# A change to a kernel

A Trainium2 kernel in raw Bass. Each change is traced through the code before it is run; then its result is given, and at the end why.

## The inputs

From the reference program:

~~~python
D_MODEL = 2048
BATCH = 1
SEQ = 256
DEPTH = 1
A_HEADS = 8
A_KV_HEADS = 2
A_HEAD_DIM = 128
IDX_HEADS = 16
IDX_DIM = 64
TOPK_MAX = 256
M_HEADS = 8
M_Q_LORA = 512
M_KV_LORA = 256
M_NOPE = 128
M_ROPE = 64
M_V = 128
D_FF = 5632
CONV_W = 3
ROPE_THETA = 500000.0
ROT_FRACTION = 4
EPS = 1e-6
Q_BLOCK = 128
N_ADA = 6
IN_SIZES = (A_HEADS * A_HEAD_DIM, A_KV_HEADS * A_HEAD_DIM, A_KV_HEADS * A_HEAD_DIM,
            IDX_HEADS * IDX_DIM, IDX_DIM, IDX_HEADS,
            M_Q_LORA, M_KV_LORA, M_ROPE,
            D_MODEL, D_MODEL)
IN_DIM = sum(IN_SIZES)
IDX_W_SCALE = (IDX_HEADS * IDX_DIM) ** -0.5
N_MIXERS = 3
GRID_W = 64
BRANCH_W = D_MODEL
NORM_EPS = 1e-6
POOL_WINDOWS = (2, 4, 8, 16)
N_POOL_GROUPS = 4
POOL_GROUP_DIM = BRANCH_W // N_POOL_GROUPS
GLA_HEADS = 4
GLA_KEY_W = D_MODEL // 2
GLA_VAL_W = BRANCH_W
GLA_DK = GLA_KEY_W // GLA_HEADS
GLA_DV = GLA_VAL_W // GLA_HEADS
GLA_LOWRANK = 16
GLA_TAU = 16.0
GLA_CHUNK = 64
ATTN_HEAD_DIM = 128
ATTN_KV_HEADS = 4
def setup_inputs(seed=0):
    out = dict(first_inputs(seed))
    for name, value in second_inputs(seed + 1).items():
        if name != "x":
            out[name + "_2"] = value
    return out
def setup_inputs(seed=0):
    import zlib
    import numpy as np
    out = dict(_drawn_inputs(seed))
    spreads = {}
    factors = {'g_attn': 8.0,
     'g_ffn': 8.0,
     'b_ada': 5.739,
     'g_qa': 8.0,
     'g_ka': 8.0,
     'g_mq_lat': 8.0,
     'g_mkv_lat': 8.0,
     'g_qm': 8.0,
     'g_km': 8.0,
     'b_conv': 33.552,
     'b_mod_2': 19.59,
     'pool_scale_2': 25.824}
    for name, (base, spread) in spreads.items():
        noise = np.random.default_rng([zlib.crc32(name.encode()), seed]).standard_normal(out[name].shape)
        drawn = base * np.exp(spread * noise) if base else spread * noise
        out[name] = jnp.asarray(drawn.astype(out[name].dtype))
    for name, factor in factors.items():
        out[name] = (out[name] * factor).astype(out[name].dtype)
    return out
~~~

## The kernel

This version passes the check below. Parts that the changes do not touch are left out, as marked.

~~~python
from contextlib import ExitStack
import numpy as np
import concourse.bass as bass
from concourse import mybir
F32 = mybir.dt.float32
F32R = mybir.dt.float32r
I32 = mybir.dt.int32
ALU = mybir.AluOpType
ACT = mybir.ActivationFunctionType
AX = mybir.AxisListType.X
P = 128
D = 2048
S = 256
TOK = S // P
NC = 512
RAW, RING = 8, 4
D_FF = 5632
H, HD, ROT = 8, 128, 32
# ... lines 19 to 34 left out
C_QA, C_KA, C_QI, C_KI, C_MQ, C_MKV, C_GATE = 0, 1024, 1536, 2560, 2640, 3152, 3472
PHASES = {}
# ... lines 37 to 41 left out
    PHASES[_name] = (_t, _c, _n, _k)
# ... lines 43 to 48 left out
SH_A, SC_A, SH_F, GT_A, SC_F, GT_F, SH_2, SC_2, GT_2 = range(9)
# ... lines 50 to 55 left out
def summed(r):
    return ("cols", COLS.index(r) + 1) if r in COLS else ("rows", 2 * ROWS.index(r) + 2)
class Order:
    def __init__(self, eng, sem):
        self.eng, self.sem, self.base, self.n = eng, sem, 0, 0
    def link(self, ins):
        self.n += 1
        ins.then_inc(self.sem, 1)
        self.eng.wait_ge(self.sem, self.base + self.n)
# ... lines 65 to 70 left out
def build(nc, A, out):
    ctx = ExitStack()
    with ctx:
# ... lines 74 to 80 left out
        sa_hi = sb("sa_hi", [P, 16, S], F32R)
        sa_lo = sb("sa_lo", [P, 16, S], F32R)
# ... lines 83 to 86 left out
        ident = sb("ident", [P, P])
        ones = sb("ones", [P, P])
# ... lines 89 to 92 left out
        gate_a = sb("gate_a", [P, 16])
# ... lines 94 to 145 left out
        sb_hi = sb("sb_hi", [P, 16, S], F32R)
        sb_lo = sb("sb_lo", [P, 16, S], F32R)
# ... lines 148 to 153 left out
        M = [ctx.enter_context(nc.psum_tensor(f"misc{a}", [P, NC], F32)) for a in range(4)]
        gates_dram = nc.dram_tensor("gates_dram", (8, P, TOK, NC), F32, kind="Internal").ap()
        raw_landed = [sem(f"raw_landed{i}") for i in range(RAW)]
        hi_ready, lo_ready, tile_used, chunk_evac = sem("hi_ready"), sem("lo_ready"), sem("tile_used"), sem("chunk_evac")
        ada_landed = [sem(f"ada_landed{i}") for i in range(2)]
        start_landed = [sem(f"start_landed{i}") for i in range(4)]
        ada_used, cols_summed, rows_summed, mod_ready, gt_ready = (sem(n) for n in (
# ... lines 161 to 171 left out
        A_staged, A_turned, A_qT, A_logits, A_maxed, A_probs, A_pT, A_pT_evac, A_o, A_o_evac, A_v = (sem("A_" + n) for n in (
# ... lines 173 to 177 left out
        spread_ready, gate_spread = sem("spread_ready"), sem("gate_spread")
        gate_loaded = [sem(f"gate_loaded{i}") for i in range(2)]
        o_hi, o_lo, res_landed, bias_landed = sem("o_hi"), sem("o_lo"), sem("res_landed"), sem("bias_landed")
        m_ready, m_turned, m_hi, m_lo, x_updated = (sem(n) for n in ("m_ready", "m_turned", "m_hi", "m_lo", "x_updated"))
# ... lines 182 to 195 left out
        oTA = pq[:, :, :].rearrange("p (h t) d -> p h (t d)", t=TOK)
# ... lines 197 to 199 left out
        gv2 = gv[:, :, :].rearrange("p a n -> p (a n)").rearrange("p (t n) -> p t n", t=TOK)
# ... lines 201 to 206 left out
        def _(sp):
# ... lines 208 to 215 left out
            sp.dma_start(ident[:, :], A["identity"]).then_inc(vec_landed, 16)
# ... lines 217 to 233 left out
            cols = [None, C_QI, C_QI + NC, C_MQ, C_KA, C_QA, C_QA + NC]
# ... lines 235 to 244 left out
            for c in range(4):
                lo = min(2 * MD * c, 8 * MD - NC)
                for k in range(2):
                    tile_in(t, 0, W["w_mq_up"][:, 2 * k:2 * k + 2, lo:lo + NC])
                    t += 1
            for c in range(4):
                tile_in(t, 0, W["w_mkv_up"][:, 0:2, c * NC:(c + 1) * NC])
                t += 1
            def cut(w, j, c, base=0, first=0):
                return w[:, first + 2 * j:first + 2 * j + 2, bass.ds(c * NC + base, NC)]
            def stream(name, w, base=0, first=0):
                t0, _, n, k = PHASES[name]
                assert k == 8
                with sp.Fori(0, n) as i:
# ... lines 259 to 261 left out
            with sp.Fori(0, 4) as i:
                for j in range(8):
                    tile_in(PHASES["proj"][0] + j, i * 8, cut(W["w_pa"] if j < 4 else W["w_pb"], j % 4, i))
            stream("wo", W["w_o"])
            for part, pairs in enumerate(PAIRS):
                with sp.Fori(0, pairs) as i:
                    for j in range(16):
                        tile_in(PHASES[f"up{part}"][0] + j, i * 16,
                                cut(W["w_up"], j % 8, i, 4 * part * NC + (D_FF if j >= 8 else 0)))
# ... lines 271 to 273 left out
            for c in range(4):
                for j in range(6):
                    tile_in(t, 0, W["w_down"][:, 32 + 2 * j:34 + 2 * j, c * NC:(c + 1) * NC])
                    t += 1
            with sp.Fori(0, 4) as i:
# ... lines 279 to 281 left out
            for n in range(4):
                for j in range(8):
                    tile_in(t, 0, W["pool_w_in_2"][:, 2 * j:2 * j + 2, D + n * NC:D + (n + 1) * NC])
# ... lines 285 to 294 left out
        def _(pool):
            nc.gpsimd.memset(ones[:, :], 1.0).then_inc(ones_ready, 1)
            def ada_in(n, off=0):
                src, reg = REGION_SRC[n // 16]
                if n >= 34:
                    pool.wait_ge(ada_used, n - 1 + off)
                tile = ada_src[src][:, bass.ds(off + n % 16, 1), reg * D:(reg + 1) * D].rearrange("p a n -> p (a n)")
                pool.dma_start(ada_ring[:, n % 2, :], tile).then_inc(ada_landed[n % 2], 16)
            ada_in(32)
            ada_in(33)
# ... lines 305 to 308 left out
                pool.dma_start(gains[:, col:col + n], A[name].broadcast_to([P, n])).then_inc(att_landed, 16)
                col += n
            pool.dma_start(posf[:, 0, :].bitcast(I32), A["positions"].rearrange("a (t p) -> p (a t)", p=P),
                           allow_slow_non_contiguous=True).then_inc(att_landed, 16)
            pool.dma_start(tabs[:, 1, 0, :], A["inv_freq"].broadcast_to([P, 56])).then_inc(att_landed, 16)
            for n in range(34, 48):
                ada_in(n)
# ... lines 316 to 324 stand in the diff
            pool.dma_start(U[:, 1, :, :], gates_dram[4]).then_inc(gate_loaded[1], 16)
            pool.dma_start(gt[:, :], A["b_ada"][:, 2 * D:3 * D].broadcast_to([P, D])).then_inc(bias_landed, 16)
            pool.dma_start(X[:, :, :], xv).then_inc(res_landed, 16)
# ... lines 328 to 339 stand in the diff
                with pool.Fori(0, 8) as i:
                    for j in range(2):
                        ada_in(16 * r + j, i * 2)
            pool.wait_ge(f_lo, sum(PAIRS))
            pool.dma_start(cv[:, :, :], A["pool_matrix"]).then_inc(pmat_landed, 16)
            pool.wait_ge(x_updated, 16)
            pool.dma_start(gt[:, :], A["b_mod_2"][:, 2 * D:3 * D].broadcast_to([P, D])).then_inc(bias_landed, 16)
# ... lines 347 to 349 left out
        def _(act):
            def split(tb, off=0):
                if tb >= TILES:
                    return
                act.wait_ge(raw_landed[tb % RAW], 16 * (tb // RAW + 2) + off * 2)
                if tb >= RING:
                    act.wait_ge(tile_used, tb - RING + 1 + off)
                nc.scalar.copy(whi[:, tb % RING, :, :], raw[:, tb % RAW, :, :]).then_inc(hi_ready, 1)
# ... lines 358 to 363 left out
            def norm_hi(tmpv, hi, k0, npair):
                for b in range(npair):
                    act.wait_ge(nrm_evac, pairs[0] + 1)
                    nc.scalar.copy(hi[:, k0 + 2 * b:k0 + 2 * b + 2, :].rearrange("p a n -> p (a n)"),
                                   tmpv[:, pairs[0] % 2, :]).then_inc(nrm_hi, 1)
                    pairs[0] += 1
            def chunk_of(name, c, i=0, per=1):
                t0, c0, _, k = PHASES[name]
                act.wait_ge(tile_used, i * (per * k) + (t0 + (c + 1) * k))
# ... lines 373 to 384 left out
            norm_hi(start_tmp, sa_hi, 0, 8)
# ... lines 386 to 422 left out
            for b in range(4):
                act.wait_ge(qi_turned, b + 1)
                nc.scalar.copy(qiT[:, 2 * b:2 * b + 2, :].rearrange("p a n -> p (a n)"), M[b][:, :]).then_inc(qi_evac, 1)
            ahead(33)
            act.wait_ge(qi_turned, 5)
            nc.scalar.copy(kiT[:, :], M[0][:, 0:S]).then_inc(qi_evac, 1)
# ... lines 429 to 432 left out
            nc.scalar.copy(warm[:, :], rstd[:, 0:1]).then_inc(xsq_done, 1)
# ... lines 434 to 468 left out
            for c in range(4):
                ahead(t0 + 2 * c + 2 + RING)
                if c == 1:
                    act.wait_ge(k_turned, 1)
                    nc.scalar.copy(kT[:, :, :].rearrange("p a n -> p (a n)"), M[0][:, :]).then_inc(k_evac, 1)
# ... lines 474 to 499 left out
            nc.scalar.copy(warm[:, :], hstat[:, 0, 52:53]).then_inc(hs_ready, 1)
# ... lines 501 to 503 left out
            def gates_out(c, i):
                _, c0, _, _ = PHASES["gate"]
# ... lines 506 to 519 left out
            def o_out(oT, h, ready, bank, done):
                act.wait_ge(ready, h + 1)
                nc.scalar.copy(oT[:, bass.ds(h, 1), 0:S].rearrange("p a n -> p (a n)"), bank[:, 0:S]).then_inc(done, 1)
            with act.Fori(0, 2) as i:
                nc.scalar.copy(vA[:, :, :], pkv[:, :, bass.ds(i * HD + 256, HD)]).then_inc(A_v, 1)
                for c in range(2):
                    tb, off, h = PHASES["gate"][0] + 8 * c + RING, i * 16, i * 4 + 2 * c
                    split(tb, off)
                    for s in range(2):
                        split(tb + 1 + s, off)
                        act.wait_ge(A_turned, h + s + 1)
                        nc.scalar.copy(qTA[:, s, :], M[0][:, s * S:(s + 1) * S]).then_inc(A_qT, 1)
# ... lines 532 to 535 left out
                    nc.scalar.copy(pTA[:, 0, :], M[3][:, 0:384]).then_inc(A_pT_evac, 1)
                    exps(prA, 1, h + 1, A_maxed, A_exp)
                    split(tb + 5, off)
                    o_out(oTA, h, A_o, M[1], A_o_evac)
                    split(tb + 6, off)
                    act.wait_ge(A_pT, h + 2)
                    nc.scalar.copy(pTA[:, 1, :], M[0][:, 0:384]).then_inc(A_pT_evac, 1)
                    split(tb + 7, off)
                    o_out(oTA, h + 1, A_o, M[2], A_o_evac)
                    gates_out(c, i)
            with act.Fori(0, 2) as i:
                for c in range(2):
                    tb, off, h = PHASES["gate"][0] + 32 + 8 * c + RING, i * 16, i * 4 + 2 * c
                    nc.scalar.copy(vB[:, :, :, :].rearrange("p s t d -> p (s t) d"), mkv[:, bass.ds(h * 2, 4), NOPE:NOPE + MV]).then_inc(B_v, 1)
# ... lines 550 to 552 left out
                    nc.scalar.copy(nT[:, 0, :, :].rearrange("p a n -> p (a n)"), M[0][:, :]).then_inc(B_nT, 1)
# ... lines 554 to 556 left out
                    nc.scalar.copy(nT[:, 1, :, :].rearrange("p a n -> p (a n)"), M[2][:, :]).then_inc(B_nT, 1)
# ... lines 558 to 561 left out
                    nc.scalar.copy(pTB[:, 0, :], M[0][:, 0:384]).then_inc(B_pT_evac, 1)
                    exps(prB, 1, h + 1, B_maxed, B_exp)
                    split(tb + 6, off)
                    o_out(oTB, h, B_o, M[1], B_o_evac)
                    act.wait_ge(B_pT, h + 2)
                    nc.scalar.copy(pTB[:, 1, :], M[2][:, 0:384]).then_inc(B_pT_evac, 1)
                    split(tb + 7, off)
                    o_out(oTB, h + 1, B_o, M[3], B_o_evac)
# ... lines 570 to 577 stand in the diff
                    act.wait_ge(m_turned, n * 2 + (q + 1))
                    nc.scalar.copy(sb_hi[:, bass.ds(n * 4 + 2 * q, 2), :], bank2(M[q])).then_inc(m_hi, 1)
            t0 = PHASES["proj"][0] + RING
            for j in range(8):
                split(t0 + j)
            with act.Fori(0, 3) as i:
                for j in range(8):
# ... lines 585 to 606 stand in the diff
                for q in range(2):
                    act.wait_ge(u_turned, pg * 4 + (2 * side + q + 1))
                    for b in range(2):
                        col = pg * 4 + (44 * side + 2 * q + b)
                        last = nc.scalar.activation(cv[:, 4 * side + 2 * q + b, :], M[2 * side + q][:, b * S:(b + 1) * S],
                                                    ACT.Identity, bias=cvec[:, 3, bass.ds(col, 1)], scale=cvec[:, 2, bass.ds(col, 1)])
                last.then_inc(cv_based, 1)
            def ffn_hi(pg, pl):
                act.wait_ge(gv_ready, pg + 1)
                nc.scalar.copy(sb_hi[:, bass.ds(pl * 4, 4), :], gv[:, :, :]).then_inc(f_hi, 1)
            def up_pair(part, i, shift, first):
# ... lines 618 to 632 left out
                for t in range(TOK):
                    last = nc.scalar.copy(U[:, 0, t, :], pair[t][:, :])
# ... lines 635 to 645 left out
                for t in range(TOK):
                    last = nc.scalar.copy(U[:, 1, t, :], pair[t][:, :])
                last.then_inc(chunk_evac, 1)
            for part, n in enumerate(PAIRS):
                up_pair(part, 0, 0, True)
                with act.Fori(0, n - 1) as i:
                    up_pair(part, i, 1, False)
                t0, _, _, k = PHASES[f"down{part}"]
                for c in range(4):
# ... lines 655 to 660 left out
                    if part == 2:
                        if c == 0:
                            nc.scalar.activation(warm[:, :], ident[:, 0:1], ACT.Sqrt)
                        squares("down2", c)
            sqrt_of_norm()
            norm_hi(gv2, sa_hi, 0, 8)
            def pooled_hi(c):
                for q in range(2):
                    act.wait_ge(p_turned, 2 * c + q + 1)
                    nc.scalar.copy(sb_hi[:, 4 * c + 2 * q:4 * c + 2 * q + 2, :], bank2(M[2 * (c % 2) + q])).then_inc(p_hi, 1)
# ... lines 671 to 683 left out
            def y_high(n):
                act.wait_ge(y_scaled, n + 1)
                nc.scalar.copy(sb_hi[:, 4 * n:4 * n + 4, :], gv[:, :, :]).then_inc(y_hi, 1)
# ... lines 687 to 714 left out
            for h in range(2):
                half = slice(h * D // 2, (h + 1) * D // 2)
                nc.scalar.activation(X[:, 1, half], X[:, 1, half], ACT.Copy, scale=rstd[:, 1:2]).then_inc(outA, 1)
            for h in range(2):
                half = slice(h * D // 2, (h + 1) * D // 2)
                act.wait_ge(outA, h + 1)
                act.dma_start(outv[:, 1, half], X[:, 1, half]).then_inc(storedA, 16)
            act.wait_ge(storedA, 32)
        @block.vector
        def _(dve):
            V = nc.vector
            order = Order(dve, dve_order)
            link = order.link
            def split(tb, off=0):
                if tb >= TILES:
                    return
                dve.wait_ge(hi_ready, tb + 1 + off)
                V.tensor_tensor(wlo[:, tb % RING, :, :], raw[:, tb % RAW, :, :], whi[:, tb % RING, :, :].bitcast(F32),
                                ALU.subtract).then_inc(lo_ready, 1)
            def ada_begin(r):
                if r:
                    kind, count = summed(r - 1)
                    dve.wait_ge(cols_summed if kind == "cols" else rows_summed, count)
                link(V.memset(ada_acc[:, :], 0.0))
            def ada(n, off=0):
                src = REGION_SRC[n // 16][0]
                if n < 32:
                    dve.wait_ge(start_landed[n % 4], 16 * (n // 4 + 1) + off * 4)
                    tile = start_ring[:, n % 4, :]
                else:
                    dve.wait_ge(ada_landed[n % 2], 16 * ((n - 32) // 2 + 1) + off * 8)
                    tile = ada_ring[:, n % 2, :]
                if n:
                    dve.wait_ge(ada_used, n + off)
                V.scalar_tensor_tensor(out=ada_acc[:, :], in0=tile, scalar=cact[:, src, bass.ds(off + n % 16, 1)],
                                       in1=ada_acc[:, :], op0=ALU.mult, op1=ALU.add).then_inc(ada_used, 1)
            def shift_ready(r, v):
                dve.wait_ge(cols_summed, summed(r)[1])
                V.tensor_tensor(mod_b[:, :], M[0][:, 0:16], vecs[:, v:v + 16], ALU.add).then_inc(mod_ready, 1)
            def scale_ready(r, v, gain=None):
                dve.wait_ge(cols_summed, summed(r)[1])
# ... lines 756 to 760 left out
                last.then_inc(mod_ready, 1)
            def gate_ready(r, half, b):
                k = ROWS.index(r)
                dve.wait_ge(bias_landed, 16 * (k + 2))
                dve.wait_ge(rows_summed, 2 * k + half + 1)
                for n in range(2):
                    cols = slice((2 * half + n) * NC, (2 * half + n + 1) * NC)
                    last = V.tensor_tensor(gt[:, cols], M[b + n][:, :], gt[:, cols], ALU.add)
                last.then_inc(gt_ready, 1)
# ... lines 770 to 774 left out
            def norm_x(squares):
                dve.wait_ge(xsq_done, squares)
                link(V.reduce_sum(rstd[:, 0:TOK], ssq[:, :, :], AX))
                V.tensor_scalar(stat[:, 0, 0:TOK], rstd[:, 0:TOK], 1.0 / D, EPS, ALU.mult, ALU.add).then_inc(ms_ready, 1)
# ... lines 779 to 783 left out
            def norm_lo(tmpv, hi, lo, k0, npair, scale, bias):
                def low(b, p):
                    dve.wait_ge(nrm_hi, p + 1)
                    V.tensor_tensor(lo[:, k0 + 2 * b:k0 + 2 * b + 2, :].rearrange("p a n -> p (a n)"), tmpv[:, p % 2, :],
                                    hi[:, k0 + 2 * b:k0 + 2 * b + 2, :].rearrange("p a n -> p (a n)").bitcast(F32),
                                    ALU.subtract).then_inc(nrm_lo, 1)
# ... lines 790 to 831 left out
            dve.wait_ge(mod_ready, 2)
# ... lines 833 to 894 left out
            V.tensor_scalar(stat[:, 0, TOK:2 * TOK], rstd[:, TOK:2 * TOK], 1.0 / KVLORA, EPS, ALU.mult, ALU.add).then_inc(ms_ready, 1)
# ... lines 896 to 916 left out
            for b in range(4):
                ahead(53 + b)
                for _ in range(TOPK // 16):
                    link(V.max(out=m8[:, :], in_=selbias[:, b // 2, :]))
                    link(V.match_replace(out=selbias[:, b // 2, :], in_to_replace=m8[:, :], in_values=selbias[:, b // 2, :], imm_value=TAKEN))
            link(V.tensor_scalar(selbias[:, :, :], selbias[:, :, :], TAKEN / 2, MASKED, ALU.is_gt, ALU.mult))
            link(V.tensor_tensor(selbias[:, :, :], selbias[:, :, :], causal[:, :, :], ALU.add))
            ahead(57)
            V.tensor_scalar(hstat[:, 0, 0:4], hstat[:, 0, 0:4], 1.0 / HD, EPS, ALU.mult, ALU.add).then_inc(hs_ms, 1)
            dve.wait_ge(hs_sqrt, 1)
            link(V.reciprocal(hstat[:, 1, 0:4], hstat[:, 1, 0:4]))
            for t in range(TOK):
                for g in range(GROUPS):
                    k = pkv[:, t, g * HD:(g + 1) * HD]
                    last = V.scalar_tensor_tensor(out=k, in0=k, scalar=hstat[:, 1, 2 * t + g:2 * t + g + 1], in1=gains[:, HD:2 * HD],
                                                  op0=ALU.mult, op1=ALU.mult)
            link(last)
# ... lines 934 to 936 left out
            link(V.tensor_tensor(kbase[:, :, :], kr, gains[:, 448 + NOPE:640].unsqueeze(1).broadcast_to([P, TOK, MROT]), ALU.mult))
# ... lines 938 to 943 left out
            assert ada_next[0] == 16 * GT_A, ada_next[0]
            ahead(72)
            shift_ready(SH_F, V_SHF)
            ada_begin(GT_A)
            dve.wait_ge(hs_ready, 1)
            km = hstat[:, 0, 36:52].rearrange("p (h t) -> p h t", t=TOK)
            link(V.tensor_tensor(km, km, hstat[:, 0, 52:54].unsqueeze(1).broadcast_to([P, H, TOK]), ALU.add))
            V.tensor_scalar(hstat[:, 0, 4:20], hstat[:, 0, 4:20], 1.0 / HD, EPS, ALU.mult, ALU.add)
            V.tensor_scalar(hstat[:, 0, 20:52], hstat[:, 0, 20:52], 1.0 / MD, EPS, ALU.mult, ALU.add).then_inc(hs_ms, 1)
            dve.wait_ge(hs_sqrt, 2)
            link(V.reciprocal(hstat[:, 1, 4:52], hstat[:, 1, 4:52]))
            def head_rstd(i, at):
                return hstat[:, 1, bass.ds(i * 8 + at, 1)]
            def row(v, i, at, width):
                return v[:, bass.ds(i * 8 + at, 1), 0:width].rearrange("p a n -> p (a n)")
            def logits_in(pr, s, bank, bias, width, ready, h, maxed):
                dve.wait_ge(ready, h + 1)
                link(V.scalar_tensor_tensor(out=pr[:, s, :, :].rearrange("p a n -> p (a n)"), in0=bank[:, :], scalar=float(width) ** -0.5,
                                            in1=bias[:, :, :].rearrange("p a n -> p (a n)"), op0=ALU.mult, op1=ALU.add))
                V.tensor_reduce(smax[:, s, 0, :], pr[:, s, :, :], AX, ALU.max, negate=True).then_inc(maxed, 1)
            def normalise(pr, s, h, exped, probs):
                dve.wait_ge(exped, h + 1)
                link(V.reciprocal(smax[:, s, 1, :], smax[:, s, 1, :]))
                for t in range(TOK):
                    last = V.tensor_scalar(pr[:, s, t, :], pr[:, s, t, :], smax[:, s, 1, t:t + 1], None, ALU.mult)
                last.then_inc(probs, 1)
            def stage_A(i, c, s):
                for t in range(TOK):
                    a = 4 * c + 2 * s + t
                    last = V.scalar_tensor_tensor(out=qsA[:, s, t, :], in0=row(pq, i, a, HD), scalar=head_rstd(i, 4 + a),
                                                  in1=gains[:, 0:HD], op0=ALU.mult, op1=ALU.mult)
                link(last)
                rope(qsA[:, s, :, :].unsqueeze(2), 0, 16, ropeA, 2, (TOK, 1), A_staged)
            with dve.Fori(0, 2) as i:
                order.enter(i, 16)
                for c in range(2):
                    tb, off, h = PHASES["gate"][0] + 8 * c + RING, i * 16, i * 4 + 2 * c
                    stage_A(i, c, 0)
                    split(tb, off)
                    stage_A(i, c, 1)
                    split(tb + 1, off)
                    split(tb + 2, off)
                    logits_in(prA, 0, M[1], selbias, HD, A_logits, h, A_maxed)
                    split(tb + 3, off)
# ... lines 988 to 1002 stand in the diff
                    V.scalar_tensor_tensor(out=ksB[:, s, t, 0:NOPE], in0=row(mkv, i, a, NOPE), scalar=head_rstd(i, 36 + a),
                                           in1=gains[:, 448:448 + NOPE], op0=ALU.mult, op1=ALU.mult)
                    V.tensor_scalar(ksB[:, s, t, NOPE:MD], kbase[:, t, :], head_rstd(i, 36 + a), None, ALU.mult)
                    last = V.scalar_tensor_tensor(out=qsB[:, s, t, :], in0=row(mq, i, a, MD), scalar=head_rstd(i, 20 + a),
                                                  in1=gains[:, 256:448], op0=ALU.mult, op1=ALU.mult)
                link(last)
# ... lines 1009 to 1012 left out
            with dve.Fori(0, 2) as i:
                order.enter(i, 16)
                for c in range(2):
# ... lines 1016 to 1022 left out
                    split(tb + 3, off)
                    rotated_out(1, h + 1)
                    logits_in(prB, 0, M[1], causal, MD, B_logits, h, B_maxed)
                    split(tb + 4, off)
                    normalise(prB, 0, h, B_exp, B_probs)
                    logits_in(prB, 1, M[3], causal, MD, B_logits, h + 1, B_maxed)
                    split(tb + 5, off)
# ... lines 1030 to 1045 stand in the diff
                dve.wait_ge(tile_used, i * 8 + (t0 + 8 * n + 4 * side + 4))
                dve.wait_ge(gate_loaded[side], i * 16 + 16 * (n + 1))
                dst = merged if side == 0 else gv2
                for t in range(TOK):
                    last = V.tensor_tensor(dst[:, t, :], acc[(c0 + side) % 2][t][:, :], U[:, side, t, :], ALU.mult)
                last.then_inc(chunk_evac, 1)
                if side:
                    dve.wait_ge(chunk_evac, i * 2 + (c0 + 2 * n + 2))
                    V.tensor_tensor(merged, merged, gv2, ALU.add).then_inc(m_ready, 1)
                    dve.wait_ge(m_ready, i + (n + 1))
            def merged_lo(n):
                for q in range(2):
                    dve.wait_ge(m_hi, n * 2 + (q + 1))
                    V.tensor_tensor(sb_lo[:, bass.ds(n * 4 + 2 * q, 2), :], bank2(M[q]),
                                    sb_hi[:, bass.ds(n * 4 + 2 * q, 2), :].bitcast(F32), ALU.subtract).then_inc(m_lo, 1)
            def proj(n, i, first):
                tb, off = PHASES["proj"][0] + RING + 8 * n, i * 8
                for j in range(4):
# ... lines 1064 to 1090 stand in the diff
                dve.wait_ge(tile_used, i * (2 * k) + (t0 + (c + 1) * k))
                cols = bass.ds(i * 2 * NC + c * NC, NC)
                for t in range(TOK):
                    last = V.tensor_tensor(gv2[:, t, :], acc[(c0 + c) % 2][t][:, :], gt[:, cols], ALU.mult)
                last.then_inc(chunk_evac, 1)
                dve.wait_ge(chunk_evac, i * 2 + (c0 + c + 1))
                V.tensor_tensor(X[:, :, cols], X[:, :, cols], gv2, ALU.add).then_inc(x_updated, 1)
                dve.wait_ge(x_updated, i * 2 + (UPDATES[name] + c + 1))
            t0 = PHASES["wo"][0]
# ... lines 1100 to 1109 stand in the diff
            norm_x(TOK + 5)
            norm_lo(gv2, sa_hi, sa_lo, 0, 8, mod_s, mod_b)
            def conv(side, pg):
                dve.wait_ge(cv_based, pg * 2 + (side + 1))
                for tap, lag in ((1, 1), (0, 2)):
                    for b in range(4):
                        v = cv[:, 4 * side + b, lag:S]
                        last = V.scalar_tensor_tensor(out=v, in0=M[2 * side + b // 2][:, (b % 2) * S:(b % 2) * S + S - lag],
                                                      scalar=cvec[:, tap, bass.ds(pg * 4 + (44 * side + b), 1)], in1=v,
                                                      op0=ALU.mult, op1=ALU.add)
                    if lag == 1:
                        link(last)
                    else:
                        last.then_inc(cv_done, 1)
            def times(pg):
                dve.wait_ge(cv_done, pg * 2 + 2)
                dve.wait_ge(silu_done, pg + 1)
                V.tensor_tensor(gv[:, :, :], cv[:, 0:4, :], cv[:, 4:8, :], ALU.mult).then_inc(gv_ready, 1)
            def ffn_lo(pg, pl):
                dve.wait_ge(f_hi, pg + 1)
                V.tensor_tensor(sb_lo[:, bass.ds(pl * 4, 4), :], gv[:, :, :], sb_hi[:, bass.ds(pl * 4, 4), :].bitcast(F32),
                                ALU.subtract).then_inc(f_lo, 1)
            def up_pair(part, i, shift, first, n):
# ... lines 1133 to 1144 left out
                ada(n, i * 4)
                split(t0 + RING + 7, off)
                ada(n + 1, i * 4)
# ... lines 1148 to 1151 left out
                ada(n + 2, i * 4)
                split(t0 + RING + 13, off)
                split(t0 + RING + 14, off)
                ada(n + 3, i * 4)
                split(t0 + RING + 15, off)
            for part, n in enumerate(PAIRS):
                first = (16 * GT_F, 16 * SH_2 + 8, 16 * GT_2)[part]
                if part != 1:
                    ada_begin(first // 16)
                up_pair(part, 0, 0, True, first)
                peeled = 1
                if part == 1:
                    up_pair(part, 0, 1, False, first + 4)
                    shift_ready(SH_2, V_SH2)
                    ada_begin(SC_2)
                    peeled = 2
                with dve.Fori(0, n - peeled) as i:
# ... lines 1169 to 1171 left out
                t0, _, _, k = PHASES[f"down{part}"]
                for c in range(4):
                    for j in range(k):
# ... lines 1175 to 1181 left out
                        if c == 0 and j == k - 1 and part == 0:
                            gate_ready(GT_F, 1, 0)
                            dve.wait_ge(gt_ready, 4)
# ... lines 1185 to 1196 left out
            def pooled_lo(c):
                for q in range(2):
                    dve.wait_ge(p_hi, 2 * c + q + 1)
                    k = 4 * c + 2 * q
                    V.tensor_tensor(sb_lo[:, k:k + 2, :], bank2(M[2 * (c % 2) + q]), sb_hi[:, k:k + 2, :].bitcast(F32),
                                    ALU.subtract).then_inc(p_lo, 1)
# ... lines 1203 to 1218 left out
            def y_low(n):
                dve.wait_ge(y_hi, n + 1)
                V.tensor_tensor(sb_lo[:, 4 * n:4 * n + 4, :], gv[:, :, :], sb_hi[:, 4 * n:4 * n + 4, :].bitcast(F32),
                                ALU.subtract).then_inc(y_lo, 1)
                dve.wait_ge(y_lo, n + 1)
            for n in range(4):
                t0, c0, _, _ = PHASES[f"gp{n}"]
# ... lines 1226 to 1238 left out
                dve.wait_ge(tile_used, t0 + 10)
# ... lines 1240 to 1242 left out
            def final_gain(c):
                dve.wait_ge(xsq_done, TOK + 9 + c + 1)
                cols = slice(c * NC, (c + 1) * NC)
                V.tensor_tensor(X[:, :, cols], X[:, :, cols], fgain[:, cols].unsqueeze(1).broadcast_to([P, TOK, NC]), ALU.mult).then_inc(fg_applied, 1)
            t0 = PHASES["pout"][0]
            dve.wait_ge(gt_ready, 6)
# ... lines 1249 to 1261 left out
            V.tensor_scalar(stat[:, 0, 0:TOK], rstd[:, 0:TOK], 1.0 / D, EPS, ALU.mult, ALU.add).then_inc(ms_ready, 1)
# ... lines 1263 to 1266 left out
            for h in range(2):
                half = slice(h * D // 2, (h + 1) * D // 2)
                V.tensor_scalar(X[:, 0, half], X[:, 0, half], rstd[:, 0:1], None, ALU.mult).then_inc(outD, 1)
        @block.tensor
        def _(pe):
            mm = nc.tensor.matmul
            def tile(tb, off, hi, lo, ks, pair, first, last):
# ... lines 1274 to 1281 left out
                end.then_inc(tile_used, 1)
# ... lines 1283 to 1285 left out
            def tiles(name, c, js, hi, lo, i=0, per=1, k0=0, wait=None):
                t0, c0, _, k = PHASES[name]
                for j in js:
                    if j == 0:
                        bank_free(c0 + c, i, per)
                    if wait:
                        wait(j)
                    tile(t0 + c * k + j, i * (per * k), hi, lo, (k0 + 2 * j, k0 + 2 * j + 1), acc[(c0 + c) % 2], j == 0, j == k - 1)
            def sum_cols(r):
                pe.wait_ge(ada_used, 16 * (r + 1))
                for b in range(16):
                    last = mm(M[0][:, b:b + 1], ada_acc[:, b * P:(b + 1) * P], ones[:, 0:1], start=True, stop=True)
                last.then_inc(cols_summed, 1)
# ... lines 1299 to 1320 left out
            nc.tensor.transpose(M[1][:, P:P + 22], vstage[0:22, 1, :], ident[0:22, 0:22]).then_inc(vec_turned, 1)
# ... lines 1322 to 1325 left out
            pe.wait_ge(mod_ready, 1)
            sum_cols(SC_A)
            pe.wait_ge(mod_ready, 2)
            norm_turn(lambda t, k: xs[:, t, k * P:(k + 1) * P], 8)
            at = [0]
            def upto(n):
                while at[0] < n:
                    t = at[0]
                    if t < PHASES["mq"][0]:
                        tiles("in", t // 8, (t % 8,), sa_hi, sa_lo, wait=(lambda j: pe.wait_ge(nrm_lo, j + 1)) if t < 8 else None)
# ... lines 1336 to 1358 left out
            for b in range(4):
# ... lines 1360 to 1362 left out
                for h in range(4 * b, 4 * b + 4):
                    if b:
                        pe.wait_ge(relu_ready, h - 3)
                    part = slice(ID * (h % 2), ID * (h % 2 + 1))
                    for t in range(TOK):
                        last = mm(M[h % 4][:, t * S:(t + 1) * S], qiT[part, h // 2, t * P:(t + 1) * P], kiT[part, :], start=True, stop=True)
# ... lines 1369 to 1372 left out
            for g in range(GROUPS):
                for t in range(TOK):
                    last = nc.tensor.transpose(M[0][:, g * S + t * P:g * S + (t + 1) * P], pkv[:, t, g * HD:(g + 1) * HD], ident[:, :])
# ... lines 1376 to 1378 left out
            sum_cols(SH_F)
            pe.wait_ge(mod_ready, 3)
            def turn_probs(pr, s, bank, ready, h, done):
                pe.wait_ge(ready, h + 1)
                nc.tensor.transpose(bank[:, 0:P], pr[:, s, 0, 0:P], ident[:, :])
                nc.tensor.transpose(bank[:, P:2 * P], pr[:, s, 1, 0:P], ident[:, :])
                nc.tensor.transpose(bank[:, 2 * P:3 * P], pr[:, s, 1, P:2 * P], ident[:, :]).then_inc(done, 1)
            def weigh(pT, s, v, bank, evac, h, done):
                pe.wait_ge(evac, h + 1)
                mm(bank[:, 0:S], v[0], pT[:, s, 0:S], start=True, stop=False, skip_group_check=True)
                mm(bank[:, P:S], v[1], pT[:, s, S:384], start=False, stop=True, skip_group_check=True).then_inc(done, 1)
            def turn_A(s, h):
                pe.wait_ge(A_staged, h + 1)
                for t in range(TOK):
                    last = nc.tensor.transpose(M[0][:, s * S + t * P:s * S + (t + 1) * P], qsA[:, s, t, :], ident[:, :])
                last.then_inc(A_turned, 1)
            def logits_A(i, s, h):
                pe.wait_ge(A_qT, h + 1)
                for t in range(TOK):
                    last = mm(M[1 + s][:, t * S:(t + 1) * S], qTA[:, s, t * P:(t + 1) * P],
# ... lines 1399 to 1401 left out
            with pe.Fori(0, 2) as i:
                for c in range(2):
                    h = i * 4 + 2 * c
                    def gate(*js):
                        tiles("gate", c, js, sa_hi, sa_lo, i, 2)
# ... lines 1407 to 1414 left out
                    turn_probs(prA, 0, M[3], A_probs, h, A_pT)
                    gate(5)
                    if c == 0:
                        pe.wait_ge(A_v, i + 1)
                    weigh(pTA, 0, values, M[1], A_pT_evac, h, A_o)
                    gate(6)
# ... lines 1421 to 1428 stand in the diff
                    for t in range(TOK):
                        at = slice(x * S + t * P, x * S + (t + 1) * P)
                        nc.tensor.transpose(M[2 * s][:, at], v[:, s, t, 0:NOPE], ident[:, :])
                        last = nc.tensor.transpose(M[1 + 2 * s][0:MROT, at], v[:, s, t, NOPE:MD], ident[:, :])
                last.then_inc(B_turned, 1)
            def logits_B(s, h):
                pe.wait_ge(B_nT, h + 1)
                pe.wait_ge(B_rT, h + 1)
                for t in range(TOK):
                    bank = M[1 + 2 * s][:, t * S:(t + 1) * S]
                    mm(bank, nT[:, s, 0, t * P:(t + 1) * P], nT[:, s, 1, :], start=True, stop=False)
                    last = mm(bank, rT[0:MROT, s, 0, t * P:(t + 1) * P], rT[0:MROT, s, 1, :], start=False, stop=True)
                last.then_inc(B_logits, 1)
            with pe.Fori(0, 2) as i:
                for c in range(2):
                    h = i * 4 + 2 * c
                    def gate(*js):
                        tiles("gate", 4 + c, js, sa_hi, sa_lo, i, 2)
# ... lines 1447 to 1461 left out
            def merged_turn(n):
                pe.wait_ge(m_ready, n + 1)
                for q in range(2):
                    for b in range(2):
                        for t in range(TOK):
                            blk = (2 * q + b) * P
                            last = nc.tensor.transpose(M[q][:, b * S + t * P:b * S + (t + 1) * P], merged[:, t, blk:blk + P], ident[:, :])
                    last.then_inc(m_turned, 1)
            def proj(n, i, first):
                ready = [lambda j, s=s: pe.wait_ge(o_lo, 2 * s + j // 2 + 1) for s in range(2)] if first else [None, None]
                tiles("proj", 2 * n, (0, 1), sa_hi, sa_lo, i, 2, wait=ready[0])
                if not first:
                    merged_turn(i)
# ... lines 1475 to 1497 stand in the diff
            def turn(side):
                for q in range(2):
                    for b in range(2):
                        for t in range(TOK):
                            blk = (2 * q + b) * P
                            last = nc.tensor.transpose(M[2 * side + q][:, b * S + t * P:b * S + (t + 1) * P],
                                                       U[:, side, t, blk:blk + P], ident[:, :])
                    last.then_inc(u_turned, 1)
            def up_pair(part, i, shift, first, wait=None):
# ... lines 1507 to 1509 left out
                tiles(name, c, range(4), sa_hi, sa_lo, i, 2, wait=wait)
# ... lines 1511 to 1513 left out
                tiles(name, c, range(4, 8), sa_hi, sa_lo, i, 2, wait=wait)
                tiles(name, c + 1, range(4), sa_hi, sa_lo, i, 2)
                pe.wait_ge(chunk_evac, i * 2 + (c0 + c + 1))
                turn(0)
                tiles(name, c + 1, range(4, 8), sa_hi, sa_lo, i, 2)
            for part, n in enumerate(PAIRS):
                up_pair(part, 0, 0, True, (lambda j: pe.wait_ge(nrm_lo, 12 + j)) if part == 0 else None)
                peeled = 1
                if part == 1:
                    up_pair(part, 0, 1, False)
                    pe.wait_ge(cv_done, 2 * 5 + 1)
                    sum_cols(SH_2)
                    pe.wait_ge(mod_ready, 6)
                    peeled = 2
                with pe.Fori(0, n - peeled) as i:
                    up_pair(part, i, peeled, False)
                _, c0, nn, _ = PHASES[f"up{part}"]
# ... lines 1531 to 1533 left out
                tiles(name, 0, range(k - 4), sb_hi, sb_lo)
# ... lines 1535 to 1539 left out
                tiles(name, 0, (k - 4, k - 3), sb_hi, sb_lo)
                pe.wait_ge(f_lo, 4 * part + n)
                tiles(name, 0, (k - 2,), sb_hi, sb_lo)
                if part == 0:
                    pe.wait_ge(gt_ready, 3)
                    sum_rows(GT_F, 1, 0)
                tiles(name, 0, (k - 1,), sb_hi, sb_lo)
                for c in range(1, 4):
                    tiles(name, c, range(k), sb_hi, sb_lo)
                if part == 1:
                    pe.wait_ge(cv_done, 2 * (4 * part + n) - 1)
                    sum_cols(SC_2)
                    pe.wait_ge(mod_ready, 7)
            norm_turn(lambda t, k: X[:, t, k * P:(k + 1) * P], 8)
            def pooled(c):
# ... lines 1555 to 1558 left out
                for q in range(2):
                    for b in range(2):
                        blk = (2 * q + b) * P
                        for t in range(TOK):
                            last = mm(M[2 * (c % 2) + q][:, b * S:(b + 1) * S], U[:, c % 2, t, blk:blk + P], cv[:, 2 * c + t, :],
                                      start=t == 0, stop=t == TOK - 1)
                    last.then_inc(p_turned, 1)
            for c in range(4):
                wait = (lambda j: pe.wait_ge(nrm_lo, 20 + j)) if c == 0 else None
                tiles("pin", c, range(4), sa_hi, sa_lo, wait=wait)
                if c:
                    pooled(c - 1)
                tiles("pin", c, range(4, 8), sa_hi, sa_lo, wait=wait)
# ... lines 1572 to 1582 left out
            for n in range(4):
                for j in range(8):
# ... lines 1585 to 1590 left out
                    if n == 1 and j == 3:
                        pe.wait_ge(gt_ready, 5)
                        sum_rows(GT_2, 1, 2)
                    if n and j == 5:
                        if n == 2:
                            pe.wait_ge(gt_ready, 6)
# ... lines 1597 to 1635 left out
~~~

## The check

Each version is built for the chip and then run in the instruction-level simulator with its race detector on. The run must end, and the outputs must be finite and agree with the reference within bounds. A version can fail by a data race, a semaphore race, a deadlock, NaN or inf, wrong values, a read of memory that it has not written, or a refusal by the build. The simulator fills memory that was never written with NaN and refuses most reads of bytes that still belong to an earlier tile. The race detector takes semaphore waits and drains, with what follows from them, as order. Queue order serves between TensorE's matmuls and transposes, except in the row-tile case below; on another engine it does not order a compute instruction's write after an earlier compute instruction's read, whatever the distance. It also counts as data races, when nothing orders them, two engines on one PSUM bank and 32-partition quadrant, reads included; two matmuls from different row tiles of one tiling mode into one bank and quadrant; and two Pool instructions in which different Q7 cores both read or both write the same 16 partitions, the cores being counted from each operand's start partition. A wait on an engine's compute instruction covers its earlier compute instructions. Most reads of SBUF or PSUM bytes last written under another tensor's name are refused, padding included.

## Change 1, to the kernel above

~~~diff
--- before.py
+++ after.py
@@ -316,9 +316,6 @@
             with pool.Fori(0, 8) as i:
                 for j in range(2):
                     ada_in(16 * GT_A + j, i * 2)
-            with pool.Fori(0, 4) as i:
-                for j in range(2):
-                    ada_in(16 * SC_F + j, i * 2)
             pool.wait_ge(o_lo, 4)
             pool.wait_ge(gstage_free, 16 * 9)
             pool.dma_start(U[:, 0, :, :], gates_dram[0]).then_inc(gate_loaded[0], 16)
@@ -328,12 +325,13 @@
             _, c0, _, _ = PHASES["proj"]
             with pool.Fori(0, 3) as i:
                 for cc in range(2):
+                    ada_in(16 * SC_F + cc, i * 2)
                     pool.wait_ge(chunk_evac, i * 2 + (c0 + cc + 1))
                     pool.dma_start(U[:, cc, :, :], gates_dram[bass.ds(i + (4 * cc + 1), 1), :, :, :]
                                    .rearrange("a p t n -> p (a t) n")).then_inc(gate_loaded[cc], 16)
-            with pool.Fori(0, 4) as i:
+            with pool.Fori(0, 5) as i:
                 for j in range(2):
-                    ada_in(16 * SC_F + 8 + j, i * 2)
+                    ada_in(16 * SC_F + 6 + j, i * 2)
             pool.wait_ge(x_updated, 4)
             pool.dma_start(gt[:, :], A["b_ada"][:, 5 * D:6 * D].broadcast_to([P, D])).then_inc(bias_landed, 16)
             for r in (GT_F, SH_2, SC_2, GT_2):
@@ -570,8 +568,6 @@
                     gates_out(4 + c, i)
             act.wait_ge(B_o_evac, H)
             for b in range(2):
-                nc.scalar.copy(sa_hi[:, 4 * b:4 * b + 4, :], oTA[:, 4 * b:4 * b + 4, :]).then_inc(o_hi, 1)
-            for b in range(2):
                 nc.scalar.copy(sa_hi[:, 8 + 4 * b:12 + 4 * b, :], oTB[:, 4 * b:4 * b + 4, 0:S]).then_inc(o_hi, 1)
             def merged_hi(n):
                 for q in range(2):
@@ -585,22 +581,20 @@
                     split(t0 + 8 + j, i * 8)
                     if j == 3:
                         merged_hi(i)
-            merged_hi(3)
             def squares(name, c, i=0):
                 act.wait_ge(x_updated, i * 2 + (UPDATES[name] + c + 1))
                 for t in range(TOK):
                     last = nc.scalar.activation(U[:, 0, t, :], X[:, t, bass.ds(i * 2 * NC + c * NC, NC)], ACT.Square,
                                                 accum_out=ssq[:, t, bass.ds(i * 2 + c, 1)])
                 last.then_inc(xsq_done, 1)
-            def out_product(name):
-                t0, _, _, k = PHASES[name]
-                with act.Fori(0, 2) as i:
-                    for c in range(2):
-                        for j in range(8):
-                            split(t0 + 8 * c + j + RING, i * 16)
-                        squares(name, c, i)
             nc.scalar.activation(warm[:, :], ident[:, 0:1], ACT.Sqrt)
-            out_product("wo")
+            t0 = PHASES["wo"][0] + RING
+            for c in range(4):
+                for j in range(8):
+                    if c == 0 and j == 3:
+                        merged_hi(3)
+                    split(t0 + 8 * c + j)
+                squares("wo", c)
             sqrt_of_norm()
             norm_hi(gv2, sa_hi, 0, 8)
             def conv_base(side, pg):
@@ -988,15 +982,12 @@
                     normalise(prA, 0, h, A_exp, A_probs)
                     logits_in(prA, 1, M[2], selbias, HD, A_logits, h + 1, A_maxed)
                     split(tb + 4, off)
-                    ada(16 * GT_A + 4 * c, i * 8)
                     normalise(prA, 1, h + 1, A_exp, A_probs)
-                    for j in range(1, 4):
-                        split(tb + 4 + j, off)
-                        ada(16 * GT_A + 4 * c + j, i * 8)
+                    split(tb + 5, off)
+                    for j in range(2):
+                        ada(16 * GT_A + 2 * c + j, i * 4)
+                        split(tb + 6 + j, off)
                 order.leave(2)
-            dve.wait_ge(cols_summed, summed(GT_A)[1])
-            V.tensor_copy(gate_a[:, :], M[0][:, 0:16]).then_inc(mod_ready, 1)
-            ada_begin(SC_F)
             def stage_B(i, c, s):
                 for t in range(TOK):
                     a = 4 * c + 2 * s + t
@@ -1030,16 +1021,21 @@
                     normalise(prB, 1, h + 1, B_exp, B_probs)
                     for j in range(2):
                         split(tb + 6 + j, off)
-                        ada(16 * SC_F + 2 * c + j, i * 4)
+                        ada(16 * GT_A + 8 + 2 * c + j, i * 4)
                 order.leave(2)
+            dve.wait_ge(tile_used, PHASES["proj"][0])
+            dve.wait_ge(A_o_evac, H)
+            for b in range(2):
+                at = slice(4 * b, 4 * b + 4)
+                link(V.tensor_copy(sa_hi[:, at, :], oTA[:, at, :]))
+                V.tensor_tensor(sa_lo[:, at, :], oTA[:, at, :], sa_hi[:, at, :].bitcast(F32), ALU.subtract).then_inc(o_lo, 1)
             for b in range(2):
                 dve.wait_ge(o_hi, b + 1)
-                V.tensor_tensor(sa_lo[:, 4 * b:4 * b + 4, :], oTA[:, 4 * b:4 * b + 4, :], sa_hi[:, 4 * b:4 * b + 4, :].bitcast(F32),
-                                ALU.subtract).then_inc(o_lo, 1)
-            for b in range(2):
-                dve.wait_ge(o_hi, b + 3)
                 V.tensor_tensor(sa_lo[:, 8 + 4 * b:12 + 4 * b, :], oTB[:, 4 * b:4 * b + 4, 0:S], sa_hi[:, 8 + 4 * b:12 + 4 * b, :].bitcast(F32),
                                 ALU.subtract).then_inc(o_lo, 1)
+            dve.wait_ge(cols_summed, summed(GT_A)[1])
+            V.tensor_copy(gate_a[:, :], M[0][:, 0:16]).then_inc(mod_ready, 1)
+            ada_begin(SC_F)
             dve.wait_ge(o_lo, 4)
             def half(n, side, i=0):
                 t0, c0, _, _ = PHASES["proj"]
@@ -1064,27 +1060,27 @@
                     split(tb + j, off)
                 if not first:
                     merged_lo(i)
+                ada(16 * SC_F + 2 * n, i * 2)
                 half(n, 0, i)
                 for j in range(4, 8):
                     split(tb + j, off)
+                ada(16 * SC_F + 2 * n + 1, i * 2)
                 half(n, 1, i)
             proj(0, 0, True)
             with dve.Fori(0, 3) as i:
                 proj(1, i, False)
-            merged_lo(3)
-            dve.wait_ge(mod_ready, 4)
-            dve.wait_ge(bias_landed, 16)
             spread = gv2.rearrange("p t (k n) -> p (t k) n", n=P)
-            for half_ in range(2):
+            def diagonals_of_gate(half):
                 for k in range(8):
-                    last = V.tensor_scalar(spread[:, k, :], ident[:, :], gate_a[:, 8 * half_ + k:8 * half_ + k + 1], None, ALU.mult)
+                    last = V.tensor_scalar(spread[:, k, :], ident[:, :], gate_a[:, 8 * half + k:8 * half + k + 1], None, ALU.mult)
                 last.then_inc(spread_ready, 1)
-                dve.wait_ge(gate_spread, half_ + 1)
+            def gate_a_ready(half):
+                dve.wait_ge(bias_landed, 16)
+                dve.wait_ge(gate_spread, half + 1)
                 for n in range(2):
-                    cols = slice((2 * half_ + n) * NC, (2 * half_ + n + 1) * NC)
+                    cols = slice((2 * half + n) * NC, (2 * half + n + 1) * NC)
                     last = V.tensor_tensor(gt[:, cols], M[2 + n][:, :], gt[:, cols], ALU.add)
                 last.then_inc(gt_ready, 1)
-            dve.wait_ge(gt_ready, 2)
             dve.wait_ge(res_landed, 16)
             def update(name, c, i=0):
                 t0, c0, _, k = PHASES[name]
@@ -1100,10 +1096,20 @@
             n = 16 * SC_F + 8
             for c in range(4):
                 for j in range(8):
-                    if j in ((1, 4, 6), (1, 4, 6), (1, 4), ())[c]:
+                    if c == 0 and j == 3:
+                        merged_lo(3)
+                        dve.wait_ge(mod_ready, 4)
+                        diagonals_of_gate(0)
+                    if j in ((1, 4), (1, 4, 6), (1, 4, 6), ())[c]:
                         ada(n)
                         n += 1
                     split(t0 + 8 * c + j + RING)
+                    if c == 0 and j == 5:
+                        gate_a_ready(0)
+                        diagonals_of_gate(1)
+                    if c == 0 and j == 7:
+                        gate_a_ready(1)
+                        dve.wait_ge(gt_ready, 2)
                     if c == 3 and j == 3:
                         scale_ready(SC_F, V_SCF, V_GFFN)
                 update("wo", c)
@@ -1421,8 +1427,6 @@
                     turn_probs(prA, 1, M[0], A_probs, h + 1, A_pT)
                     gate(7)
                     weigh(pTA, 1, values, M[2], A_pT_evac, h + 1, A_o)
-            sum_cols(GT_A)
-            pe.wait_ge(mod_ready, 4)
             def turn_B(s, h):
                 pe.wait_ge(B_staged, h + 1)
                 for x, v in enumerate((qsB, ksB)):
@@ -1475,23 +1479,31 @@
                 tiles("proj", 2 * n, (2, 3), sa_hi, sa_lo, i, 2, wait=ready[0])
                 tiles("proj", 2 * n + 1, range(4), sa_hi, sa_lo, i, 2, k0=8, wait=ready[1])
             proj(0, 0, True)
+            sum_cols(GT_A)
+            pe.wait_ge(mod_ready, 4)
             with pe.Fori(0, 3) as i:
                 proj(1, i, False)
+            pe.wait_ge(m_lo, 6)
+            def spread_gate(half):
+                pe.wait_ge(spread_ready, half + 1)
+                if half:
+                    pe.wait_ge(gt_ready, 1)
+                for k in range(8):
+                    last = mm(M[2 + k // 4][:, (k % 4) * P:(k % 4 + 1) * P], ones[:, :],
+                              gv2[:, k // 4, (k % 4) * P:(k % 4 + 1) * P], start=True, stop=True)
+                last.then_inc(gate_spread, 1)
+            tiles("wo", 0, (0, 1), sb_hi, sb_lo)
             merged_turn(3)
+            tiles("wo", 0, range(2, 6), sb_hi, sb_lo)
+            spread_gate(0)
             pe.wait_ge(m_lo, 8)
-            for c in range(4):
-                for j in range(8):
-                    tiles("wo", c, (j,), sb_hi, sb_lo)
-                    if c == 0 and j in (1, 3):
-                        pe.wait_ge(spread_ready, j // 2 + 1)
-                        if j == 3:
-                            pe.wait_ge(gt_ready, 1)
-                        for k in range(8):
-                            last = mm(M[2 + k // 4][:, (k % 4) * P:(k % 4 + 1) * P], ones[:, :],
-                                      gv2[:, k // 4, (k % 4) * P:(k % 4 + 1) * P], start=True, stop=True)
-                        last.then_inc(gate_spread, 1)
-                    if c == 3 and j == 1:
-                        sum_cols(SC_F)
+            tiles("wo", 0, (6, 7), sb_hi, sb_lo)
+            spread_gate(1)
+            for c in (1, 2):
+                tiles("wo", c, range(8), sb_hi, sb_lo)
+            tiles("wo", 3, (0, 1), sb_hi, sb_lo)
+            sum_cols(SC_F)
+            tiles("wo", 3, range(2, 8), sb_hi, sb_lo)
             pe.wait_ge(gt_ready, 2)
             pe.wait_ge(mod_ready, 5)
             norm_turn(lambda t, k: X[:, t, k * P:(k + 1) * P], 8)
~~~

### Trace

1. Hunks in order.
- Pool, 316: the 4-trip loop loading SC_F tiles 64..71 goes.
- Pool, 328: `ada_in(16 * SC_F + cc, i * 2)` enters the gate reload loop (tiles 64..69); the later loop makes 5 trips from 70 (tiles 70..79). Touches `ada_ring`, `ada_landed`, `ada_used`.
- ACT, 570: the copies `oTA` to `sa_hi[0:8]` go; `o_hi` falls from 4 increments to 2.
- ACT, 585: `merged_hi(3)` moves into the unrolled "wo" loop.
- DVE, 988: GT_A weighting halves in stage A; the `cols_summed` wait, `gate_a` copy and `ada_begin(SC_F)` leave.
- DVE, 1030: stage B does the second half of GT_A. Then come the `sa_hi`/`sa_lo` work for `oTA`, the `oTB` lows, and the `cols_summed` wait, `gate_a` copy and `ada_begin(SC_F)`.
- DVE, 1064 and 1100: SC_F ada calls in `proj`; `merged_lo(3)` and gate spreading inside "wo".
- PE, 1421: `sum_cols(GT_A)` and its `mod_ready` wait go.
- PE, 1475: both return after `proj(0, 0, True)`; "wo" tile order is rearranged around `spread_gate`. Banks M[0], M[2], M[3].

2. Pool tile numbers. GT_A still loads 48..63. New SC_F loads: i=0 gives 64, 65; i=1 gives 66, 67; i=2 gives 68, 69. The five-trip loop gives 70, 71 up to 78, 79, with `off + n % 16` = 8+7 = 15 at the end. Each `ada_in(n)` waits `ada_used >= n-1`, so slot n%2 has been consumed by `ada(n-2)`. Sixteen tiles, none twice.

3. DVE ada numbers. Stage A: `16 * GT_A + 2 * c + j` with off 4i gives 48..51, then 52..55. Stage B: 56..59, then 60..63. The landing wait for n=56 is 16*13, and off=4 adds 32, two landings per slot, which matches. `proj(0)` gives 64, 65; `proj(1, i)` gives 66..71; "wo" adds 2+3+3 = 8, hence 72..79. Counts agree with Pool.

4. Can Pool stall DVE in `proj`? Tile 64 is issued before the wait on `chunk_evac >= c0+1`, after `ada_used >= 63`, which stage B supplies. Tile 65 is issued after `half(0,0)` and DVE consumes it after that half. For i=2, Pool waits for `half(2,1)` and then issues 70, which `proj(1, 2)` needs; `ada_used >= 69` comes from `ada(68)`. This pair does not lock.

5. `sa_hi[0:8]` written by DVE. The last readers were the gate matmuls. `dve.wait_ge(tile_used, PHASES["proj"][0])` covers every tile before proj. `oTA` is written by ACT under `A_o_evac`, and `dve.wait_ge(A_o_evac, H)` covers all 8 heads. `link(V.tensor_copy(...))` waits for the copy before the subtraction reads it, as a same-engine read after write requires according to the Trainium skill's page "VectorE: DVE Perf Modes". The `o_hi` waits became b+1 = 1, 2, matching ACT's two increments; `o_lo` still reaches 4, with 1 and 2 for `oTA`. No race here.

6. Where does DVE get `cols_summed` for GT_A now? DVE program order after stage B is: `o_lo` work, then
`dve.wait_ge(cols_summed, summed(GT_A)[1])`, the `gate_a` copy, `ada_begin(SC_F)`, `dve.wait_ge(o_lo, 4)`, and only then `proj(0, 0, True)`.
PE order after stage B is `proj(0, 0, True)`, then `sum_cols(GT_A)`. The question is whether PE can finish its `proj(0, 0, True)` while DVE is still waiting.

7. Tiles PE consumes in `proj(0, 0, True)`: `tiles("proj", 0, (0, 1))`, `tiles("proj", 0, (2, 3))`, `tiles("proj", 1, range(4), ..., k0=8)`. A proj chunk has 4 tiles: `half` waits `tile_used` at `t0 + 8 * n + 4 * side + 4`. So PE works tiles T..T+7 with T = `PHASES["proj"][0]`.

8. Which of these has DVE split before the wait? The stage B loop mirrors ACT's `tb = PHASES["gate"][0] + 32 + 8 * c + RING`, off 16i. The last call, `split(tb + 6 + j, off)` with c=1, j=1, i=1, reaches G+32+8+4+7+16 = G+67, where G is the first gate tile. Gate has 8 chunks of 8 tiles, so T = G+64 and the last split is T+3. The new lines between the loop and `proj` contain no `split`.

9. Could T+4 have been split earlier by another route? `wlo` has RING = 4 slots, and T+4 shares a slot with T. ACT's `split` of T+4 waits `tile_used >= T+1`, and DVE's waits `hi_ready >= T+5`. DVE issues `split(T+4)` from `proj`: `tb = PHASES["proj"][0] + RING + 8 * n`, with n=0, j=0. That lies after the `cols_summed` wait.

10. Does PE need it? The body of `tile` is left out (lines 1274 to 1281), so its wait is not visible. DVE alone fills `wlo` and signals `lo_ready`; chunk 1 multiplies with weights T+4..T+7, so a correct `tile` must wait for that fill. Without such a wait the passing version would race on `wlo` throughout.

11. Could an earlier increment satisfy the DVE wait? The visible column sums before this point are SC_A and SH_F, with SH_A before them. The old code placed this same wait directly before reading GT_A's sums from M[0], paired with the `sum_cols(GT_A)` now moved, so the count includes GT_A's increment. `ada_begin(SC_F)` waits for the same count. The next sum, SC_F, lies in "wo", later still.

12. The cycle, with values. PE finishes T..T+3 once `o_lo` reaches 2, then reaches T+4 and needs DVE's split. DVE has finished `o_lo` = 4 and waits for GT_A's `cols_summed`. PE issues the increment only after T+7. ACT may copy T+4..T+7 to `whi`, since `tile_used` reaches T+4, but cannot supply `wlo`. Pool waits on `chunk_evac` from `half(0,0)`, itself behind DVE. Nothing breaks the ring on any schedule.

13. Remaining places, briefly. In "wo", c=0, PE runs tiles 0..1, turns merged chunk 3, runs 2..5, then spreads half 0. DVE does `merged_lo(3)` at j=3, the diagonals, and `gate_a_ready(0)` after the split of t0+5+RING. That split needs tile t0+5 used, which PE provides before the spread, so this part is consistent. `gate_a_ready(1)` follows the split needing tile t0+7, also provided before `spread_gate(1)`. None of it is reached.

14. Weighing. Indices, ring slots and the `sa_hi` handover hold. The moved `sum_cols(GT_A)` lies behind four proj tiles whose low parts DVE prepares only after waiting for that sum. No race was found in what executes before it. The forecast is a deadlock between DVE and PE at the first proj chunks, independent of timing; the `lo_ready` wait in `tile` is an unseen link.

Verdict before the run: it deadlocks (chance of passing: 4 in 100).

### Result

The version deadlocked.

~~~text
DeadlockException: Deadlock detected!
simulate(): machine quiescent with 32 timeline(s) still parked — deadlock:
  core 0 I-15122: parked on SemWait { wait: SyncWait { sync_type: semaphore, id: 111, ant_name: Some("chunk_evac"), wait_mode: sem_ge_reg, wait_value: None, wait_reg: Some("Pool_tmp_1452") }, receive_overhead_ns: 8 }
  core 0 I-2547: parked on SemWait { wait: SyncWait { sync_type: semaphore, id: 110, ant_name: Some("tile_used"), wait_mode: sem_ge_imm, wait_value: Some(137), wait_reg: None }, receive_overhead_ns: 8 }
  core 0 I-427: parked on SemWait { wait: SyncWait { sync_type: semaphore, id: 109, ant_name: Some("lo_ready"), wait_mode: sem_ge_reg, wait_value: None, wait_reg: Some("SP_tmp_424") }, receive_overhead_ns: 0 }
  core 0 I-5790: parked on SemWait { wait: SyncWait { sync_type: semaphore, id: 119, ant_name: Some("cols_summed"), wait_mode: sem_ge_imm, wait_value: Some(4), wait_reg: None }, receive_overhead_ns: 7 }
  core 0 I-9788: parked on SemWait { wait: SyncWait { sync_type: semaphore, id: 109, ant_name: Some("lo_ready"), wait_mode: sem_ge_imm, wait_value: Some(137), wait_reg: None }, receive_overhead_ns: 29 }
[cut]
~~~

## Trying a fix

Steps 8 to 12 found it. `cols_summed` parked at 4 is DVE's GT_A wait; `lo_ready` parked at 137 is PE wanting T+4, so T = 132. Calling `sum_cols(GT_A)` before `proj(0, 0, True)` breaks the ring and leaves `ada_begin(SC_F)` ahead of the new ada calls.

~~~diff
--- before.py
+++ after.py
@@ -1479,6 +1479,6 @@
                 tiles("proj", 2 * n, (2, 3), sa_hi, sa_lo, i, 2, wait=ready[0])
                 tiles("proj", 2 * n + 1, range(4), sa_hi, sa_lo, i, 2, k0=8, wait=ready[1])
+            sum_cols(GT_A)
             proj(0, 0, True)
-            sum_cols(GT_A)
             pe.wait_ge(mod_ready, 4)
             with pe.Fori(0, 3) as i:
~~~

The sum needs only `ada_used` at 64, which stage B supplies without later PE work, so DVE gets its count of 4 and starts splitting. M[0] was likely evacuated before the last weigh, and the `mod_ready` wait still precedes `merged_turn`. The ada, landing and "wo" counts agree when recounted. The remaining risk is a race in the rearranged "wo" part, which the deadlock hid, or in a left-out line; it weighs little. Chance of passing: 87 in 100.

The patched version passed the check.

The run confirms that the ring was the fault and that the rearranged "wo" part passes; the patched version was not run on a chip. The patch cures the fault. It gives up no overlap of PE's proj tiles with DVE's GT_A adas: the first proj tile waits for `o_lo`, which DVE raises only after the last of them. The sum could also stand after `tiles("proj", 2 * n, (2, 3), ...)` when `first` holds, not tried. The forecast on M[0] rested in part on left-out lines.

## Why change 1 failed

The rule is in the code: each in-order stream waits for an increment that the other issues later. Before the change, `sum_cols(GT_A)` and DVE's wait for it both stood between stage A and stage B, so PE owed no further tile before the sum. The Trainium skill's page "Debugging Trainium Hangs" lists an unsatisfiable set of semaphore waits as a usual cause. A chip would hang too (not run).

The trace in hindsight. The forecast was right. Steps 6 to 12 decide it, and they hold: the wait stands ahead of DVE's `proj`, and PE needs a tile that DVE splits only inside it. Step 10 rested on the left-out body of `tile`; the message settles that doubt by showing the wait. Step 11's claim that the count includes GT_A agrees with the value 4, after SH_A, SC_A and SH_F. Steps 4 and 13 cleared the Pool pairing and the "wo" order, and the patched version, which keeps both, passed.

To carry over. When a reduction is moved past a matmul block on one engine, find where the engine that waits for it stands in its own stream, and check that everything the block needs from that engine, weight tiles included, is issued before that wait.
